# A change to a kernel

A Trainium2 kernel in raw Bass. Each change is traced through the code before it is run; then its result is given, and at the end why.

## The inputs

From the reference program:

~~~python
D_MODEL = 1024
BATCH = 1
SEQ = 256
DEPTH = 1
N_MEM = 256
SSD_EXPAND = 2
D_INNER = SSD_EXPAND * D_MODEL
SSD_HEAD_DIM = 64
SSD_HEADS = D_INNER // SSD_HEAD_DIM
SSD_GROUPS = 4
SSD_STATE = 128
CONV_WIDTH = 4
SSD_CHUNK = 128
XBC_DIM = D_INNER + 2 * SSD_GROUPS * SSD_STATE
MLA_HEADS = 16
QK_NOPE_DIM = 64
QK_ROPE_DIM = 32
QK_HEAD_DIM = QK_NOPE_DIM + QK_ROPE_DIM
V_HEAD_DIM = 64
Q_LORA_RANK = 384
KV_LORA_RANK = 256
ROPE_THETA = 10000.0
Q_BLOCK = 128
XA_HEADS = 4
XA_HEAD_DIM = D_MODEL // XA_HEADS
N_EXPERT_GROUPS = 4
EXPERTS_PER_GROUP = 8
N_EXPERTS = N_EXPERT_GROUPS * EXPERTS_PER_GROUP
TOP_K = 2
D_EXPERT = 256
RMS_EPS = 1e-6
IN_SPLITS = (D_INNER, XBC_DIM, SSD_HEADS, Q_LORA_RANK, KV_LORA_RANK, QK_ROPE_DIM, D_MODEL, D_MODEL)
IN_PROJ_DIM = D_INNER + XBC_DIM + SSD_HEADS + Q_LORA_RANK + KV_LORA_RANK + QK_ROPE_DIM + 2 * D_MODEL
PLE_DIM = 256
MIX_WIDTH = D_MODEL
HG_WIDTH = D_MODEL // 2
HG_HEADS = 4
HG_DK = HG_WIDTH // HG_HEADS
HG_CHUNK = 64
def setup_inputs(seed=0):
    out = dict(first_inputs(seed))
    for name, value in second_inputs(seed + 1).items():
        if name != "x":
            out[name + "_2"] = value
    return out
def setup_inputs(seed=0):
    import zlib
    import numpy as np
    out = dict(_drawn_inputs(seed))
    spreads = {}
    factors = {'ssd_norm': 3.183,
     'q_a_norm': 8.0,
     'kv_a_norm': 4.364,
     'norm_xattn': 5.792,
     'norm_mem': 3.575,
     'b_router_group': 22.523,
     'b_router_expert': 25.839,
     'hg_out_norm_2': 2.814,
     'norm_moe': 6.75,
     'sb_out_norm_2': 2.807}
    for name, (base, spread) in spreads.items():
        noise = np.random.default_rng([zlib.crc32(name.encode()), seed]).standard_normal(out[name].shape)
        drawn = base * np.exp(spread * noise) if base else spread * noise
        out[name] = jnp.asarray(drawn.astype(out[name].dtype))
    for name, factor in factors.items():
        out[name] = (out[name] * factor).astype(out[name].dtype)
    return out
~~~

## The kernel

This version passes the check below. Parts that the changes do not touch are left out, as marked.

~~~python
import numpy as np
import concourse.bass as bass
from concourse import mybir
F32 = mybir.dt.float32
F32R = mybir.dt.float32r
I32 = mybir.dt.int32
U8 = mybir.dt.uint8
ALU = mybir.AluOpType
ACT = mybir.ActivationFunctionType
AX = mybir.AxisListType
KB = 1024
NEG = -1.0e30
EPS = 1e-6
NRAW = 4
NSPL = 3
PIECE = 2048
CAP = 64
def flat(x):
    if x is None:
        return []
    if isinstance(x, list):
        return [t for y in x for t in flat(y)]
    return [x]
class Prog:
    ENGINES = ("pe", "act", "dve", "pool", "sp")
    def __init__(self, part):
        self.part = part
        self.q = {e: [] for e in self.ENGINES}
        self.held = {e: [] for e in self.ENGINES}
        self.end = {}
        self.count = {}
        self.table = self.TABLES[ACT.Ln if part in ("start", "end") else ACT.Silu]
        self.tables = {0: self.table}
    TABLES = {ACT.Ln: "natural_log_exp_and_others", ACT.Exp: "natural_log_exp_and_others",
              ACT.Silu: "silu_and_others", ACT.Sigmoid: "sigmoid_and_others", ACT.Sin: "silu_and_others"}
    def put(self, e, fn, after, chain=True):
        waits = flat(after) + self.held[e]
        self.held[e] = []
        if chain and e in ("act", "dve", "pool") and e in self.end:
            waits.append((e, self.end[e], self.part))
        self.end[e] = len(self.q[e])
        self.q[e].append((fn, waits, None))
        return e, len(self.q[e]) - 1, self.part
    def dma(self, out, in_, sem, after=None, eng="sp"):
        waits = flat(after) + self.held[eng]
        self.held[eng] = []
        self.count[sem] = self.count.get(sem, 0) + 16
        self.q[eng].append((lambda e: e.dma_start(out, in_), waits, sem))
        return "dma", sem, self.count[sem]
    def last(self):
        return [(e, self.end[e], self.part) for e in ("pe", "act", "dve", "pool") if e in self.end]
    def barrier(self):
        for e in ("pe", "act", "dve", "pool"):
            self.held[e] += [t for t in self.last() if t[0] != e]
    def act(self, out, in_, func, after=None, chain=True, **kw):
        table = self.TABLES.get(func, self.table)
        if table != self.table:
            self.table = self.tables[len(self.q["act"])] = table
        return self.put("act", lambda e: e.activation(out, in_, func, **kw), after, chain)
    def tt(self, out, a, b, op, after=None, chain=True):
        return self.put("dve", lambda e: e.tensor_tensor(out, a, b, op), after, chain)
    def ts(self, out, a, s1, s2, op0, op1=None, after=None):
        if op1 is None:
            return self.put("dve", lambda e: e.tensor_scalar(out, a, s1, None, op0), after)
        return self.put("dve", lambda e: e.tensor_scalar(out, a, s1, s2, op0, op1), after)
    def stt(self, out, a, s, b, op0, op1, after=None, chain=True):
        return self.put("dve", lambda e: e.scalar_tensor_tensor(out=out, in0=a, scalar=s, in1=b, op0=op0, op1=op1), after, chain)
    def red(self, out, a, op, after=None):
        return self.put("dve", lambda e: e.tensor_reduce(out, a, AX.X, op), after)
    def copy(self, out, a, after=None):
        return self.put("dve", lambda e: e.tensor_copy(out, a), after)
    def mm(self, out, lhsT, rhs, start=True, stop=True, after=None, loose=False):
        return self.put("pe", lambda e: e.matmul(out, lhsT, rhs, start=start, stop=stop, skip_group_check=loose), after)
    def tr(self, out, in_, ident, after=None):
        return self.put("pe", lambda e: e.transpose(out, in_, ident), after)
# ... lines 76 to 125 left out
class Weights:
    def __init__(self, P, raw, hi, lo, seq):
        self.P, self.raw, self.hi, self.lo, self.seq = P, raw, hi, lo, seq
        self.base, self.slots = 0, len(hi)
        self.rec = []
        self.nload = self.nsplit = self.i = 0
        self.limit = len(seq) if seq is not None else 0
        self.split_tok, self.load_tok, self.free_tok = {}, {}, {}
    def _load(self, j):
        views, n = self.seq[j][:2]
        s = j % NRAW
        tok = None
        for off, a, b, v in views:
            dst = self.raw[s][:, off:off + a * b].rearrange("p (a b) -> p a b", a=a) if len(views) == 1 else None
            if dst is None:
                tot = sum(x[2] for x in views)
                dst = self.raw[s][:, 0:a * tot].rearrange("p (a b) -> p a b", a=a)[:, :, off:off + b]
            tok = self.P.dma(dst, v, f"w{s}", after=self.split_tok.get(j - NRAW))
        self.load_tok[j] = tok
    def _split(self, j):
        n, maps = self.seq[j][1:]
        s, d = j % NRAW, (j - self.base) % self.slots
        raw, hi, lo = self.raw[s], self.hi[d], self.lo[d]
        for dst, src in maps or [(lambda x: x[:, 0:n], lambda x: x[:, 0:n])]:
            t = self.P.act(dst(hi), src(raw), ACT.Copy, after=[self.load_tok[j], self.free_tok.get(j - self.slots)], chain=False)
            self.split_tok[j] = self.P.tt(dst(lo), src(raw), dst(hi).bitcast(F32), ALU.subtract,
                                          after=[t, self.load_tok[j], self.free_tok.get(j - self.slots)], chain=False)
    def preload(self):
        while self.nload < NRAW:
            self._load(self.nload)
            self.nload += 1
    def ahead(self, most=None):
        stop = self.limit if most is None else min(self.limit, self.nsplit + most)
        while self.nsplit < stop and self.nsplit < self.i + self.slots and \
                (self.nsplit < self.slots or self.nsplit - self.slots in self.free_tok):
            while self.nload < len(self.seq) and self.nload <= self.nsplit:
                self._load(self.nload)
                self.nload += 1
            self._split(self.nsplit)
            self.nsplit += 1
        while self.nload < len(self.seq) and self.nload - NRAW < self.nsplit:
            self._load(self.nload)
            self.nload += 1
    def next(self, views, maps=None, out=None):
        kt, cols = views[0][1], sum(v[2] for v in views)
        n = kt * cols
        assert n <= PIECE
        self.rec.append((views, n, maps))
        if self.seq is None:
            i = self.i
            self.i += 1
            self.free_tok[i] = None
            d = 0
            tok = None
        else:
            i = self.i
            self.ahead()
            self.i += 1
            d = (i - self.base) % self.slots
            tok = self.split_tok[i]
        n = out or n
        assert n <= PIECE
        h = self.hi[d][:, 0:n].rearrange("p (a b) -> p a b", a=kt)
        l = self.lo[d][:, 0:n].rearrange("p (a b) -> p a b", a=kt)
        return h, l, tok, i
    def free(self, i, tok):
        self.free_tok[i] = tok
    def state(self):
        return self.nload, self.nsplit, self.i, dict(self.load_tok)
    def enter(self, P, state, limit, hi, lo):
        self.P, self.limit = P, limit
        self.nload, self.nsplit, self.i, load = state
        self.hi, self.lo, self.base, self.slots = hi, lo, self.i, len(hi)
        self.load_tok = dict(load)
        self.split_tok = {j: None for j in range(self.nsplit)}
        self.free_tok = {j: None for j in range(self.i)}
class Banks:
    def __init__(self, P, banks):
        self.P, self.banks, self.i = P, banks, {}
        self.tok = [None] * len(banks)
    def get(self, among=None):
        among = tuple(among or range(len(self.banks)))
        i = self.i.get(among, 0)
        self.i[among] = i + 1
        b = among[i % len(among)]
        t, self.tok[b] = self.tok[b], None
        return b, self.banks[b], t
    def free(self, b, tok):
        self.tok[b] = flat(tok)
NCONST = 8
def constants():
# ... lines 217 to 234 left out
    for i in range(7):
        L = 2 << i
        same = (p[:, None] // L) == (p[None, :] // L)
        masks[:, i, :] = same & ((p[:, None] % L) < L // 2) & ((p[None, :] % L) >= L // 2)
    reset = np.tile((np.arange(1024) % 64 != 0).astype(np.float32)[None, :], (128, 1))
    slots = np.concatenate([np.tile(np.arange(256, dtype=np.float32)[None, :], (128, 1)),
                            (128 * np.arange(16)[None, :] + p[:, None]).astype(np.float32)], axis=1)
    return {"c_slots": slots, "c_mat": cst, "c_masks": masks.reshape(128, 7 * 128), "c_reset": reset}
def program(nc, I, out, parts, mem, seq, bounds, taps=None):
    P = parts["start"]
    W = Weights(P, mem["raw"], mem["hi"][:NSPL], mem["lo"][:NSPL], seq)
    W.limit = bounds[0]
    B = Banks(P, mem["ps"])
    ends = []
    def enter(name, state, limit, count, more=0):
        nonlocal P
        P = parts[name]
        P.count = dict(count)
        W.enter(P, state, limit, mem["hi"][:NSPL + more], mem["lo"][:NSPL + more])
        B.P = P
        B.tok = [None] * len(B.banks)
        busy[0] = None
    def tap(name, ap, after):
        if taps is not None:
            t = P.dma(taps[name], ap, "taps", after=after)
            for e in ("pe", "act", "dve"):
                P.held[e].append(t)
    def kp(v, kt):
        return v.rearrange("(k p) n -> p k n", p=128)
    XUh, XUl, H, T8, T8b = mem["XUh"], mem["XUl"], mem["H"], mem["T8"], mem["T8b"]
    cst, ones = mem["cst"], mem["ones"]
    ident = cst[:, 0:128]
    n_qk, n_sl, n_st, tri, perm = (cst[:, 128 * i:128 * (i + 1)] for i in range(1, 6))
    invf, iota = cst[:, 768:769], cst[:, 776:808]
# ... lines 269 to 271 left out
    R = mem["R"]
# ... lines 273 to 289 left out
    col, at = {}, 0
# ... lines 291 to 293 left out
        col[name] = vec[:, at:at + n]
# ... lines 295 to 316 left out
    P.put("pool", lambda e: e.tensor_copy(masks[:, :], mraw[:, :]), [t_c])
    def split(h, l, src, after):
        t = P.act(h, src, ACT.Copy, after=after)
        return P.tt(l, src, h.bitcast(F32), ALU.subtract, after=[t] + flat(after))
    busy = [None]
    def norm_steps(res, src, nt, D, gain, dst, after, ng=1):
# ... lines 323 to 331 left out
        k0, k1 = cuts[0]
# ... lines 333 to 338 left out
        b, ps, tf = B.get()
# ... lines 340 to 346 left out
        for k0, k1 in cuts:
# ... lines 348 to 351 left out
        busy[0] = t2
    def norm(*args):
        res = []
        finish(norm_steps(res, *args))
        return res
    class Ready(list):
        pass
    def norm_split_steps(ready, src, nt, D, gain, h, l, after, ng=1):
        res = []
        yield from norm_steps(res, src, nt, D, gain, T8b, after, ng)
        for k0, k1, t in res:
            busy[0] = split(h[:, k0:k1, :], l[:, k0:k1, :], T8b[:, k0:k1, :], [t])
            ready += [busy[0]] * (k1 - k0)
    def norm_split(*args):
        ready = Ready()
        finish(norm_split_steps(ready, *args))
        return ready
    def triple(ps, h, l, xh, xl, kt, first, last, after, k0=0, loose=False, hl=None):
        tiles = next((x for x in after if isinstance(x, Ready) and len(x) == kt), None)
        after = [x for x in after if x is not tiles]
        for k in range(kt):
            st, sp = first and k == 0, last and k == kt - 1
            t = tiles[k] if tiles else None
            P.mm(ps, h(k), xh(k), st, False, after=[after, t], loose=loose)
            P.mm(ps, h(k), xl(k), False, False, loose=loose)
            t = P.mm(ps, l(k), xh(k), False, sp, loose=loose)
        return t
    side = []
    def advance():
        if side:
            try:
                next(side[0])
            except StopIteration:
                side.pop(0)
    def finish(gen=None):
        if gen is not None:
            for _ in gen:
                pass
        while gen is None and side:
            advance()
    def linear(w, c0, ncol, xh, xl, kt, ready, evac, k_cols=256):
        for c in range(c0, c0 + ncol, k_cols):
            h, l, tw, i = W.next([(0, kt, k_cols, kp(w, kt)[:, :, c:c + k_cols])])
            b, ps, tf = B.get()
            nt = k_cols // 128
            for j in range(nt):
                t = triple(ps[:, 256 * j:256 * j + 256], lambda k: h[:, k, 128 * j:128 * j + 128],
                           lambda k: l[:, k, 128 * j:128 * j + 128], lambda k: xh[:, k, :], lambda k: xl[:, k, :],
                           kt, True, True, [tw, tf, ready])
            W.free(i, t)
            B.free(b, evac((c - c0) // 128, nt, ps[:, 0:256 * nt].rearrange("p (t n) -> p t n", t=nt), t))
            advance()
    def linear_tok(w, c0, ncol, xh, xl, kt, ready, evac):
        for c in range(c0, c0 + ncol, 256):
            h, l, tw, i = W.next([(0, kt, 256, kp(w, kt)[:, :, c:c + 256])])
            b, ps, tf = B.get()
            for j in range(2):
                t = triple(ps[:, 256 * j:256 * j + 256], lambda k: xh[:, k, 128 * j:128 * j + 128],
                           lambda k: xl[:, k, 128 * j:128 * j + 128], lambda k: h[:, k, :], lambda k: l[:, k, :],
                           kt, True, True, [tw, tf, ready])
            W.free(i, t)
            B.free(b, evac(c - c0, ps[:, :].rearrange("p (t n) -> p t n", t=2), t))
            advance()
    def transposes(dst, srcs, after):
        toks = []
        for g in range(0, len(srcs), 4):
            b, ps, tf = B.get()
            n = min(4, len(srcs) - g)
            for j in range(n):
                t = P.tr(ps[:, 128 * j:128 * j + 128], srcs[g + j], ident, after=[after, tf, t_id])
            t = P.copy(dst(g, n), ps[:, 0:128 * n].rearrange("p (a n) -> p a n", a=n), after=[t])
            B.free(b, t)
            toks.append(t)
        return toks[-1]
    for d0 in range(0, 8, 2):
        b, ps, tf = B.get()
# ... lines 428 to 432 left out
    t_h = t
    b, ps, tf = B.get()
# ... lines 435 to 453 left out
    h, l, tw, i = W.next([(0, 8, 32, kp(w_in, 8)[:, :, 5120:5152])], rep4, 1024)
    b, ps, tf = B.get()
# ... lines 456 to 471 left out
    def ev_lora(f, n, ps, t, base):
        for j in range(n):
            d, k = dest[base + j]
            t = P.copy(d[:, k, :], ps[:, j, :], after=[t])
        return t
    linear(w_in, 5152, 512, xh, xl, 8, t_u, lambda f, n, ps, t: ev_lora(f, n, ps, t, f))
    b, ps, tf = B.get()
    for j, (c, n, m) in enumerate(((5664, 128, None), (5792, 32, rep4))):
        h, l, tw, i = W.next([(0, 8, n, kp(w_in, 8)[:, :, c:c + n])], m, 1024)
# ... lines 481 to 488 left out
    b, ps, tf = B.get()
# ... lines 490 to 504 left out
    TWO = 2.0 * np.pi
# ... lines 506 to 509 left out
    MAGIC = 12582912.0
# ... lines 511 to 521 left out
    BT, CT = R("BT", [128, 4, 256], F32, 0), R("CT", [128, 4, 256], F32, 4 * KB)
# ... lines 523 to 530 left out
    def silus():
        for dst, i, x, t in late_silu:
            acc_tok[i] = P.act(dst, x, ACT.Silu, after=[t], chain=False)
        late_silu.clear()
        return list(acc_tok)
# ... lines 536 to 563 left out
    M = R("M", [128, 2, 8, 128], F32, 64 * KB)
    CE = R("CE", [128, 8, 128], F32, 72 * KB)
# ... lines 566 to 568 left out
    CB = R("CB", [128, 2, 128], F32, 20 * KB)
# ... lines 570 to 573 left out
    def gate_y(g):
        sz = (T8, T8b)[g][:, :, :]
        t = P.act(sz, sz, ACT.Silu, after=[t_sz[0]])
        return P.tt(xs[:, 8 * g:8 * g + 8, :], xs[:, 8 * g:8 * g + 8, :], sz, ALU.mult, after=[t, t_ys[0]])
    def ssd_steps():
        t_y = t_pe = None
        b, ps, tf = B.get()
# ... lines 581 to 653 left out
    def ev_z(f, n, ps, t):
        t_sz[0] = P.act((T8, T8b)[f // 8][:, f % 8:f % 8 + n, :], ps, ACT.Copy, after=[t, last_acc])
        return t_sz[0]
# ... lines 657 to 663 left out
    def ya_steps():
        t = gate_y(1)
        for g in range(0, 16, 8):
            yield from norm_split_steps(t_ya, xs[:, g:g + 8, :], 4, 512, col["ssd_norm"][:, g:g + 8],
                                        YAh[:, g:g + 8, :], YAl[:, g:g + 8, :], [t], 2)
    side.append(ya_steps())
    advance()
    G = R("G", [128, 8, 256], F32, 0)
    t_g = [None]
    def ev_gate(f, n, ps, t):
        t_g[0] = P.act(G[:, f:f + n, :], ps, ACT.Copy, after=[t, t_ys[0]])
        return t_g[0]
    linear(w_in, 5824, 1024, xh, xl, 8, t_u, ev_gate)
    def ev_ssd(f, n, ps, t):
        t_g[0] = P.tt(G[:, f:f + n, :], G[:, f:f + n, :], ps, ALU.mult, after=[t, t_g0])
        return t_g[0]
# ... lines 680 to 701 left out
        h, l, tw, i = W.next([(0, 3, 384, kp(wq, 3)[:, :, 384 * q:384 * q + 384])], qmap)
        h, l = (x.rearrange("p a b -> p (a b)") for x in (h, l))
        b, ps, tf = B.get()
# ... lines 705 to 707 left out
        t2 = P.act(qn[:, 2 * q:2 * q + 2, :], ps[:, :].rearrange("p (a n) -> p a n", a=2), ACT.Copy, after=[t])
        B.free(b, t2)
        b, ps, tf = B.get()
# ... lines 711 to 718 left out
        b, ps, tf = B.get()
# ... lines 720 to 730 left out
        h, l, tw, i = W.next([(0, 2, 1024, kp(wkv, 2)[:, :, 1024 * q:1024 * q + 1024])], kvmap)
# ... lines 732 to 761 left out
    SC = 96.0 ** -0.5
# ... lines 763 to 832 left out
    def ev_gate2(f, n, ps, t):
        t_g[0] = P.act(G2[:, f:f + n, :], ps, ACT.Copy, after=[t, t_rope])
        return t_g[0]
# ... lines 836 to 841 left out
    def ev_mla(f, n, ps, t):
        t = P.tt(G2[:, f:f + n, :], G2[:, f:f + n, :], ps, ALU.mult, after=[t, t_g0])
        t2 = P.tt(G[:, f:f + n, :], G[:, f:f + n, :], G2[:, f:f + n, :], ALU.add, after=[t_gs])
        t_mx.extend([split(MXh[:, f:f + n, :], MXl[:, f:f + n, :], G[:, f:f + n, :], [t2])] * n)
        return t
    t_mx = Ready()
    linear(I["w_mla_out"][0], 0, 1024, OAh, OAl, 8, t_oa, ev_mla)
    def ev_res(f, n, ps, t):
        t_g[0] = P.tt(H[:, f:f + n, :], H[:, f:f + n, :], ps, ALU.add, after=[t])
        return t_g[0]
# ... lines 852 to 855 left out
    def mem_steps():
        for d0 in range(0, 8, 2):
            b, ps, tf = B.get()
            for j in range(4):
                t = P.tr(ps[:, 128 * j:128 * j + 128], memin[:, j % 2, (d0 + j // 2) * 128:(d0 + j // 2 + 1) * 128],
                         ident, after=[t_mem, tf])
            t = P.act(memT[:, d0:d0 + 2, :], ps[:, :].rearrange("p (a n) -> p a n", a=2), ACT.Copy, after=[t])
            B.free(b, t)
        yield from norm_split_steps(t_mm, memT, 8, 1024, col["norm_mem"], MMh[:, :, :], MMl[:, :, :], [t])
    side.append(mem_steps())
    linear(I["w_o"][0], 0, 1024, MXh, MXl, 8, t_mx, ev_res)
    t_h = t_g[0]
# ... lines 868 to 875 left out
    def ev_to(dst):
        def ev(f, n, ps, t):
            t_g[0] = P.act(dst[:, f:f + n, :], ps, ACT.Copy, after=[t])
            return t_g[0]
        return ev
    def ev_tok(dst):
        def ev(c, ps, t):
            t_g[0] = P.act(dst[:, :, c:c + 256], ps, ACT.Copy, after=[t])
            return t_g[0]
        return ev
# ... lines 886 to 890 left out
    PXT = [R(f"PXT{j}", [128, 4, 256], F32, (40 + 4 * j) * KB) for j in range(2)]
    OXh, OXl = R("OXh", [128, 8, 256], F32R, 0), R("OXl", [128, 8, 256], F32R, 8 * KB)
    toks = []
    for j in range(2):
# ... lines 895 to 899 left out
        for r in range(2):
            t2 = P.ts(Px[j][:, 2 * r:2 * r + 2, :], bs[r][1][:, :].rearrange("p (a n) -> p a n", a=2), 1.0 / 16, None, ALU.mult, after=[t])
            B.free(bs[r][0], t2)
        sj = sm[:, 64 * j:64 * j + 64]
        P.red(sj[:, 0:4], Px[j][:, :, :], ALU.max)
        t = P.ts(sj[:, 8:12], sj[:, 0:4], -1.0, None, ALU.mult)
        for hd in range(4):
            t2 = P.act(Px[j][:, hd, :], Px[j][:, hd, :], ACT.Exp, after=[t], bias=sj[:, 8 + hd:9 + hd], accum_out=sj[:, 16 + hd:17 + hd])
        P.put("dve", lambda e, sj=sj: e.reciprocal(sj[:, 24:28], sj[:, 16:20]), [t2])
        toks.append(P.tt(Px[j][:, :, :], Px[j][:, :, :], sj[:, 24:28].unsqueeze(2).broadcast_to([128, 4, 256]), ALU.mult))
    t_ox = Ready()
    linear_tok(I["w_xkv"][0], 1024, 1024, MMh, MMl, 8, t_mm, ev_tok(v2))
    t_v2 = t_g[0]
    for mj in range(2):
        for r in range(2):
            b, ps, tf = B.get()
            for a in range(2):
                for j in range(2):
                    t = P.tr(ps[:, 256 * a + 128 * j:256 * a + 128 * j + 128], Px[j][:, 2 * r + a, 128 * mj:128 * mj + 128], ident, after=[toks, tf])
            t_px = P.act(PXT[mj][:, 2 * r:2 * r + 2, :], ps[:, :].rearrange("p (a n) -> p a n", a=2), ACT.Copy, after=[t])
            B.free(b, t_px)
    for hd in range(4):
        b, ps, tf = B.get()
        for e in range(2):
            for mj in range(2):
                t = P.mm(ps[:, 256 * e:256 * e + 256], v2[:, mj, 256 * hd + 128 * e:256 * hd + 128 * e + 128],
                         PXT[mj][:, hd, :], mj == 0, mj == 1, after=[t_px, t_v2, tf])
        t_ox += 2 * [split(OXh[:, 2 * hd:2 * hd + 2, :], OXl[:, 2 * hd:2 * hd + 2, :], ps[:, :].rearrange("p (a n) -> p a n", a=2), [t])]
        B.free(b, t_ox[-1])
    linear(I["w_xo"][0], 0, 1024, OXh, OXl, 8, t_ox, ev_res)
    t_h = t_g[0]
    tap("h2", H[:, :, :], t_h)
    t_xt = norm_split(H, 8, 1024, col["norm_moe"], XUh[:, :, :], XUl[:, :, :], [t_h])
    CBt = R("CBt", [128, 32, 256], F32, 0)
    lg = R("lg", [128, 2, 40], F32, 32 * KB)
    rt = R("rt", [128, 256], F32, 31 * KB)
    comb = R("comb", [128, 2, 128], F32, 33 * KB)
    combT = R("combT", [128, 256], F32, 34 * KB)
    h, l, tw, i = W.next([(0, 8, 4, kp(I["w_router_group"][0], 8)), (4, 8, 32, kp(I["w_router_expert"][0], 8))])
    b, ps, tf = B.get()
    for j in range(2):
        t = triple(ps[:, 64 * j:64 * j + 36], lambda k: XUh[:, k, 128 * j:128 * j + 128], lambda k: XUl[:, k, 128 * j:128 * j + 128],
                   lambda k: h[:, k, :], lambda k: l[:, k, :], 8, True, True, [tw, tf, t_xt])
    W.free(i, t)
    t = P.tt(lg[:, :, 0:36], ps[:, 0:128].rearrange("p (a n) -> p a n", a=2)[:, :, 0:36],
             brt[:, 0:36].unsqueeze(1).broadcast_to([128, 2, 36]), ALU.add, after=[t, t_c])
    B.free(b, t)
    tap("lg", lg[:, :, 0:36], t)
    def first_of(dst, v, mx, n, s):
        P.tt(dst, v, mx.unsqueeze(2).broadcast_to([128, 2, n]), ALU.is_equal)
        P.ts(s, dst, -1000.0, 1000.0, ALU.mult, ALU.add)
        P.tt(s, s, iota[:, 0:n].unsqueeze(1).broadcast_to([128, 2, n]), ALU.add)
        P.red(rt[:, 254:256], s, ALU.min)
        return P.tt(dst, iota[:, 0:n].unsqueeze(1).broadcast_to([128, 2, n]),
                    rt[:, 254:256].unsqueeze(2).broadcast_to([128, 2, n]), ALU.is_equal)
    slots = R("slots", [128, 272], F32, 38 * KB)
    flag = mem["flag"]
    posrow = R("posrow", [128, 2, 256], F32, 36 * KB)
    ohs = R("ohs", [128, 2, 2, 32], F32, 40 * KB)
    sel = R("sel", [128, 2, 32], F32, 41 * KB)
    strict = R("strict", [128, 128], F32, 42 * KB)
    rk = R("rk", [128, 2, 64], F32, 43 * KB)
    t_slots = P.dma(slots[:, :], I["c_slots"], "slots", after=P.last())
    P.put("dve", lambda e: e.memset(comb[:, :, :], 0.0), None)
    P.tt(strict[:, :], ones[:, :], tri, ALU.subtract)
    XTh, XTl = R("XTh", [128, 2, 1024], F32R, 0), R("XTl", [128, 2, 1024], F32R, 8 * KB)
    turned_x = []
    for j in range(2):
        for q in range(2):
            b, ps, tf = B.get()
            for r in range(4):
                t = P.tr(ps[:, 128 * r:128 * r + 128], T8b[:, 4 * q + r, 128 * j:128 * j + 128], ident, after=[tf, t_xt])
            turned_x.append((b, XTh[:, j, 512 * q:512 * q + 512], XTl[:, j, 512 * q:512 * q + 512], ps[:, :], t))
    def pair(i):
        return rt[:, 2 * i:2 * i + 2]
    def eight(i):
        return rt[:, 16 * i:16 * i + 16].rearrange("p (j n) -> p j n", j=2)
    def wide(x, n):
        return x.unsqueeze(2).broadcast_to([128, 2, n])
    gl, el = lg[:, :, 0:4], lg[:, :, 4:36]
    gm, gs, gw, m1, m2, dl, w1, w2 = (pair(i) for i in range(8))
    og, s4, e4 = (rt[:, 16 + 8 * i:24 + 8 * i].rearrange("p (j n) -> p j n", j=2) for i in range(3))
    ein, o1, o2, s8, ea = (eight(i) for i in range(3, 8))
    big = rt[:, 128:192].rearrange("p (j g e) -> p j g e", j=2, g=4)
    P.red(gm, gl, ALU.max)
    t = P.tt(e4, gl, wide(gm, 4), ALU.subtract)
    t_e = P.act(e4, e4, ACT.Exp, after=[t])
    first_of(og, gl, gm, 4, s4)
    P.tt(big, el.rearrange("p j (g e) -> p j g e", g=4), og.unsqueeze(3).broadcast_to([128, 2, 4, 8]), ALU.mult)
    P.red(ein, big.rearrange("p j g e -> p j e g"), ALU.add)
    P.red(m1, ein, ALU.max)
# ... lines 991 to 993 left out
    first_of(o2, ea, m2, 8, s8)
    t = P.tt(dl, m2, m1, ALU.subtract)
    t_w = P.act(w2, dl, ACT.Exp, after=[t])
    for k, o in enumerate((o1, o2)):
        P.tt(ohs[:, :, k, :].rearrange("p j (g e) -> p j g e", g=4), o.unsqueeze(2).broadcast_to([128, 2, 4, 8]),
             og.unsqueeze(3).broadcast_to([128, 2, 4, 8]), ALU.mult)
    t_sel = P.tt(sel[:, :, :], ohs[:, :, 0, :], ohs[:, :, 1, :], ALU.add)
    P.red(gs, e4, ALU.add, after=[t_e])
    P.put("dve", lambda e: e.reciprocal(gw, gs), None)
    P.ts(m1, w2, 1.0, None, ALU.add, after=[t_w])
    P.put("dve", lambda e: e.reciprocal(w1, m1), None)
    P.tt(w1, w1, gw, ALU.mult)
    P.tt(w2, w2, w1, ALU.mult)
    P.tt(comb[:, :, 0:32], ohs[:, :, 0, :], wide(w1, 32), ALU.mult)
    P.tt(rk[:, :, 32:64], ohs[:, :, 1, :], wide(w2, 32), ALU.mult)
    P.tt(comb[:, :, 0:32], comb[:, :, 0:32], rk[:, :, 32:64], ALU.add)
    b, ps, tf = B.get()
    P.mm(ps[:, 0:32], strict[:, :], sel[:, 0, :], after=[t_sel, tf])
    P.mm(ps[:, 32:64], ones[:, :], sel[:, 0, :], True, False)
    P.mm(ps[:, 32:64], strict[:, :], sel[:, 1, :], False, True)
    P.mm(ps[:, 64:96], ones[:, :], sel[:, 0, :], True, False)
    t = P.mm(ps[:, 64:96], ones[:, :], sel[:, 1, :], False, True)
    P.stt(rk[:, :, 0:32], iota.unsqueeze(1).broadcast_to([128, 2, 32]), 64.0, ps[:, 0:64].rearrange("p (j n) -> p j n", j=2),
          ALU.mult, ALU.add, after=[t])
    P.red(rt[:, 253:254], ps[:, 64:96], ALU.max)
    B.free(b, P.copy(flag[:, 0:1], rt[:, 253:254]))
    for k in range(2):
        P.tt(rk[:, :, 32:64], ohs[:, :, k, :], rk[:, :, 0:32], ALU.mult)
        t = P.red(comb[:, :, 32 + k:33 + k], rk[:, :, 32:64], ALU.add)
    b, ps, tf = B.get()
    for j in range(2):
        t2 = P.tr(ps[:, 128 * j:128 * j + 128], comb[:, j, :], ident, after=[t, tf])
    t = P.copy(combT[:, :], ps[:, 0:256], after=[t2])
    B.free(b, t)
    tap("combT", combT[0:32, :], t)
    b, ps, tf = B.get()
    for k in range(2):
        t2 = P.mm(ps[:, 256 * k:256 * k + 256], ident[0:64, 32 + k:33 + k].broadcast_to([64, 128]), combT[0:64, :], after=[t, tf])
    t = P.copy(posrow[:, :, :], ps[:, :].rearrange("p (a n) -> p a n", a=2), after=[t2])
    B.free(b, t)
    for b, h, l, ps, t in turned_x:
        B.free(b, split(h, l, ps, [t]))
    def gated(pfx, steps, xh, xl, ready, group):
        nb = 2 * group
        hs = [R(f"{pfx}hs{j}", [128, 2, 256], F32, (40 + 2 * j) * KB) for j in range(nb)]
        ah = [R(f"{pfx}ah{j}", [128, 2, 256], F32R, (40 + 2 * (nb + j)) * KB) for j in range(nb)]
        al = [R(f"{pfx}al{j}", [128, 2, 256], F32R, (40 + 2 * (2 * nb + j)) * KB) for j in range(nb)]
        ybanks = [B.banks[4 + j] for j in range(4)]
        yfree = flat([B.tok[4 + j] for j in range(4)])
        n = len(steps)
        used = [None] * nb
        def up(e):
            g, u, _, scale, ts = steps[e]
            res = []
            for w in (g, u):
                h, l, tw, i = W.next([(0, 8, 256, kp(w, 8))])
                b, ps, tf = B.get(range(4))
                for j in range(2):
                    t = triple(ps[:, 256 * j:256 * j + 256], lambda k: h[:, k, 128 * j:128 * j + 128],
                               lambda k: l[:, k, 128 * j:128 * j + 128], lambda k: xh[:, k, :], lambda k: xl[:, k, :],
                               8, True, True, [tw, tf, ready])
                W.free(i, t)
                res.append((b, ps[:, :].rearrange("p (a n) -> p a n", a=2), t))
            s = e % nb
            (bg, pg, tg), (bu, pu, tu) = res
            t = P.act(hs[s][:, :, :], pg, ACT.Silu, after=[tg, used[s]])
            B.free(bg, t)
            t = P.tt(hs[s][:, :, :], hs[s][:, :, :], pu, ALU.mult, after=[t, tu])
            B.free(bu, t)
            if scale is not None:
                t = P.tt(hs[s][:, :, :], hs[s][:, :, :], scale.unsqueeze(1).broadcast_to([128, 2, 256]), ALU.mult, after=[ts])
            return split(ah[s][:, :, :], al[s][:, :, :], hs[s][:, :, :], [t, used[s]])
        def down(e, ta):
            h, l, tw, i = W.next([(0, 2, 1024, kp(steps[e][2], 2))])
            s = e % nb
            for d in range(8):
                ps = ybanks[d // 2][:, 256 * (d % 2):256 * (d % 2) + 256]
                for k in range(2):
                    st, sp = e == 0 and k == 0 and d % 2 == 0, e == n - 1 and k == 1
                    c = slice(128 * d, 128 * d + 128)
                    P.mm(ps, h[:, k, c], ah[s][:, k, :], st, False, after=[tw, ta, yfree], loose=True)
                    P.mm(ps, h[:, k, c], al[s][:, k, :], False, False, loose=True)
                    t = P.mm(ps, l[:, k, c], ah[s][:, k, :], False, sp, loose=True)
            W.free(i, t)
            used[s] = t
            return t
        ta = {e: up(e) for e in range(group)}
        for e0 in range(0, n, group):
            for e in range(e0 + group, min(e0 + 2 * group, n)):
                ta[e] = up(e)
            for e in range(e0, min(e0 + group, n)):
                t = down(e, ta[e])
        return [y[:, :].rearrange("p (a n) -> p a n", a=2) for y in ybanks], t
    wg, wu, wd = I["w_exp_gate"][0], I["w_exp_up"][0], I["w_exp_down"][0]
    def add_y(ys, t):
        for j in range(4):
            P.tt(H[:, 2 * j:2 * j + 2, :], H[:, 2 * j:2 * j + 2, :], ys[j], ALU.add, after=[t], chain=False)
    def dense():
        for q in range(16):
            b, ps, tf = B.get()
            for j in range(2):
                e = 2 * q + j
                t2 = P.mm(ps[:, 256 * j:256 * j + 256], ident[0:32, e:e + 1].broadcast_to([32, 128]), combT[0:32, :], after=[t, tf])
            t_cb = P.act(CBt[:, 2 * q:2 * q + 2, :], ps[:, :].rearrange("p (a n) -> p a n", a=2), ACT.Copy, after=[t2])
            B.free(b, t_cb)
        add_y(*gated("moe", [(wg[e], wu[e], wd[e], CBt[:, e, :], t_cb) for e in range(32)], XUh, XUl, None, 2))
    def sparse():
        Pg = [R(f"Pg{i}", [128, 2, 256], F32R, (16 + 2 * i) * KB) for i in range(2)]
        PT = [R(f"PT_{i}", [128, 256], F32R, (20 + i) * KB) for i in range(2)]
        ah = [R(f"spah{i}", [128, 2, 128], F32R, (22 + i) * KB) for i in range(4)]
        al = [R(f"spal{i}", [128, 2, 128], F32R, (26 + i) * KB) for i in range(4)]
        hs = [R(f"sphs{i}", [128, 256], F32, (34 + i) * KB) for i in range(2)]
        pg = R("pgrp", [128, 8, 2, 2], F32, 30 * KB)
        wsl = R("wsl", [128, 16], F32, 30 * KB + 512)
        eq = [R(f"speq{i}", [128, 256], F32, (31 + i) * KB) for i in range(2)]
        Xgh = [R(f"Xgh{i}", [128, 8, 256], F32R, (40 + 16 * i) * KB) for i in range(2)]
        Xgl = [R(f"Xgl{i}", [128, 8, 256], F32R, (48 + 16 * i) * KB) for i in range(2)]
        Yh = [XUh[:, 4 * i:4 * i + 4, :].rearrange("p a n -> p (a n)") for i in range(2)]
        Yl = [XUl[:, 4 * i:4 * i + 4, :].rearrange("p a n -> p (a n)") for i in range(2)]
        iota256, sid = slots[:, 0:256], slots[:, 256:272]
        ybanks = [B.banks[4 + j] for j in range(4)]
        dbanks = [None, None]
        for i in range(4):
            o = 64 * (1 - i % 2)
            for x in (ah[i], al[i]):
                t_z = P.ts(x[:, :, o:o + 64], ones[:, 0:128].rearrange("p (a n) -> p a n", a=2), 0.0, None, ALU.mult,
                           after=[t_slots])
        for g in range(8):
            t_pg = P.ts(pg[:, g, :, :], comb[:, :, 32:34], -256.0 * g, None, ALU.add)
        used = [None] * 4
        ready = {}
        def gather(g):
            s = g % 2
            for j in range(2):
                P.ts(eq[j][:, :], iota256, pg[:, g, j, 0:1], None, ALU.is_equal)
                t = P.stt(Pg[s][:, j, :], iota256, pg[:, g, j, 1:2], eq[j][:, :], ALU.is_equal, ALU.add, after=used)
            yield
            b, ps, tf = B.get((2, 3))
            for r in range(2):
                for j in range(2):
                    t2 = P.mm(ps[:, 2 * r:2 * r + 2], Pg[s][:, j, 128 * r:128 * r + 128].bitcast(F32),
                              comb[:, j, 4 * g + 2 * r:4 * g + 2 * r + 2], j == 0, j == 1, after=[t, tf])
            for r in range(2):
                for o in range(2):
                    p = slice(64 * o, 64 * o + 64)
                    t3 = P.act(wsl[p, 2 * g + r:2 * g + r + 1], ps[p, 2 * r + o:2 * r + o + 1], ACT.Copy, after=[t2])
            B.free(b, t3)
            toks = [t3]
            for q in range(4):
                for x, X in ((XTh, Xgh), (XTl, Xgl)):
                    b, ps, tf = B.get((2, 3))
                    for r in range(2):
                        for j in range(2):
                            k = 2 * q + r
                            t2 = P.mm(ps[:, 256 * r:256 * r + 256], x[:, j, 128 * k:128 * k + 128], Pg[s][:, j, :],
                                      j == 0, j == 1, after=[t, tf])
                    v = ps[:, :].rearrange("p (a n) -> p a n", a=2)
                    t3 = P.act(X[s][:, 2 * q:2 * q + 2, :], v, ACT.Copy, after=[t2])
                    B.free(b, t3)
                    toks.append(t3)
                    yield
            ready[g] = toks
        def up(e):
            g, s, p = e // 4, (e // 4) % 2, e // 2
            c = slice(128 * (p % 2), 128 * (p % 2) + 128)
            b, ps, tf = B.get((0, 1))
            for n, w in enumerate((wg[e], wu[e])):
                h, l, tw, i = W.next([(0, 8, 256, kp(w, 8))])
                t = triple(ps[:, 256 * n:256 * n + 256], lambda k: Xgh[s][:, k, c], lambda k: Xgl[s][:, k, c],
                           lambda k: h[:, k, :], lambda k: l[:, k, :], 8, True, True, [tw, tf, ready[g]])
                W.free(i, t)
            r = slice(64 * (e % 2), 64 * (e % 2) + 64)
            x = hs[p % 2]
            t = P.act(x[r, :], ps[r, 0:256], ACT.Silu, after=[t, turned[p % 2]])
            t = P.stt(x[r, :], x[r, :], wsl[r, p:p + 1], ps[r, 256:512], ALU.mult, ALU.mult, after=[t, ready[g]])
            B.free(b, t)
            return t
        turned = [None, None]
        def turn(p, t):
# ... lines 1173 to 1176 left out
            v = ps[:, 0:256].rearrange("p (a n) -> p a n", a=2)
            own = [((2 * p + o) % 4, slice(64 * o, 64 * o + 64)) for o in range(2)]
            for u, c in own:
                t3 = P.act(ah[u][:, :, c], v[:, :, c], ACT.Copy, after=[t2, used[u]])
            for u, c in own:
                t3 = P.tt(al[u][:, :, c], v[:, :, c], ah[u][:, :, c].bitcast(F32), ALU.subtract, after=[t3, used[u]])
            B.free(b, t3)
            return t3
        def down(e, ta):
            h, l, tw, i = W.next([(0, 2, 1024, kp(wd[e], 2))])
            u, odd = e % 4, e % 2 == 1
            if not odd:
                dbanks[:] = [B.get((2, 3)) for _ in range(2)]
            for f in range(2):
                c = slice(512 * f, 512 * f + 512)
                for k in range(2):
                    ps = dbanks[f][1][:, :]
                    P.mm(ps, ah[u][:, k, :], h[:, k, c], not odd and k == 0, False, after=[tw, ta, t_z, dbanks[f][2]])
                    P.mm(ps, al[u][:, k, :], h[:, k, c], False, False)
                    t = P.mm(ps, ah[u][:, k, :], l[:, k, c], False, odd and k == 1)
            W.free(i, t)
            used[u] = t
            return t
        back = [None, None]
        def leave(p, t):
            s = p % 2
            P.ts(eq[0][:, :], posrow[:, 0, :], sid[:, p:p + 1], None, ALU.is_equal)
            P.stt(PT[s][:, :], posrow[:, 1, :], sid[:, p:p + 1], eq[0][:, :], ALU.is_equal, ALU.add, after=[back[s]])
            for f in range(2):
                c = slice(512 * f, 512 * f + 512)
                td = split(Yh[s][:, c], Yl[s][:, c], dbanks[f][1][:, :], [t, back[s]])
                B.free(dbanks[f][0], td)
            return td
        def scatter(p, t):
            s = p % 2
            for d in range(8):
                ps = ybanks[d // 2][:, 256 * (d % 2):256 * (d % 2) + 256]
                c = slice(128 * d, 128 * d + 128)
                P.mm(ps, Yh[s][:, c], PT[s][:, :], p == 0 and d % 2 == 0, False, after=[t], loose=True)
                t2 = P.mm(ps, Yl[s][:, c], PT[s][:, :], False, p == 15, loose=True)
            back[s] = t2
            return t2
        def step():
            if not work:
                return
            try:
                next(work[0])
            except StopIteration:
                work.pop()
        work = [gather(0)]
        while work:
            step()
        up(0)
        tu, late = up(1), None
        for p in range(16):
            if p % 2 == 0 and p < 14:
                work.append(gather(p // 2 + 1))
                step()
            if p < 15:
                up(2 * p + 2)
            step()
            ta = turn(p, tu)
            if p < 15:
                tu = up(2 * p + 3)
            while len(work) > 0:
                step()
            if late:
                scatter(*late)
# ... lines 1245 to 1252 left out
    after_sparse, n_sparse = W.state(), dict(P.count)
    if seq is None:
        W.rec = W.rec[:state[2]]
    enter("dense", state, bounds[1], count, 1)
# ... lines 1257 to 1259 left out
    enter("end", W.state(), bounds[2], P.count)
    t_h = None
    t_h = [x[2] for x in norm(H, 8, 1024, col["norm_final"], H, [t_h])]
    if seq is not None:
        W.ahead(1)
    tap("h3", H[:, :, :], t_h)
    reset = R("reset", [128, 1024], F32, 70 * KB)
    t_reset = P.dma(reset[:, :], I["c_reset"], "reset", after=P.last())
    t_u2 = Ready()
    steps = norm_split_steps(t_u2, H, 8, 1024, col["attn_pre_norm_2"], XUh[:, :, :], XUl[:, :, :], [t_h])
    next(steps)
    if seq is not None:
        W.ahead(1)
    finish(steps)
    w2 = I["w_in_2"][0]
# ... lines 1275 to 1278 left out
    def ev_f(dst, func):
        def ev(f, n, ps, t):
            t_g[0] = P.act(dst[:, f:f + n, :], ps, func, after=[t])
            return t_g[0]
        return ev
# ... lines 1284 to 1296 left out
    OO = R("OO", [128, 8, 256], F32, 40 * KB)
    oh, osb = OO[:, 0:4, :], OO[:, 4:8, :]
    t_o = []
    def hgrn_steps():
# ... lines 1301 to 1311 left out
        P.stt(a(e2), a(hz), 0.0, a(e1), ALU.min, ALU.subtract, after=[t])
# ... lines 1313 to 1320 left out
        P.tt(a(e3), a(e3), a(e2), ALU.add, after=[t])
# ... lines 1322 to 1333 left out
        def build(lv):
            L = 2 << lv
            m = L // 2
            X = Xs[lv % 2]
# ... lines 1338 to 1365 left out
        def scores(lv):
            X = Xs[lv % 2]
# ... lines 1368 to 1410 left out
    def flat4(x):
        return x[:, 0:6, :].rearrange("p a n -> p (a n)").rearrange("p (a n) -> p a n", a=4)
# ... lines 1413 to 1440 left out
        b, ps, tf = B.get()
# ... lines 1442 to 1460 left out
    def mi_steps():
        res = []
        yield from norm_steps(res, OO, 4, 512, vec[:, i0:i0 + 8], T8b, [t_o, P.last()], 2)
        yield
        t_hg[0] = P.act(a(hg), a(hg), ACT.Silu, after=[t_g[0]])
        t = P.tt(T8b[:, 0:4, :], T8b[:, 0:4, :], a(hg), ALU.mult, after=[t_hg[0]])
        t_mi.extend([split(MIh[:, 0:4, :], MIl[:, 0:4, :], T8b[:, 0:4, :], [t])] * 4)
        t_mi.extend([split(MIh[:, 4:8, :], MIl[:, 4:8, :], T8b[:, 4:8, :], [res[1][2]])] * 4)
        busy[0] = t_mi[4]
# ... lines 1470 to 1475 left out
    def post(src, gain, after):
        for k0, k1, t in norm(src, 8, 1024, gain, T8b, after):
            busy[0] = t = P.tt(H[:, k0:k1, :], H[:, k0:k1, :], T8b[:, k0:k1, :], ALU.add)
        return t
    t_h = post(mx, col["attn_post_norm_2"], [t_g[0]])
# ... lines 1481 to 1490 left out
        t2 = P.copy(ff[:, 2 * j:2 * j + 2, :], ys[j], after=[t])
        B.free(4 + j, t2)
    t_h = post(ff, col["ffn_post_norm_2"], [t2])
    tap("h5", H[:, :, :], t_h)
    t_p = P.dma(pin[:, :, :], I["p_2"][0, 0].rearrange("(t p) d -> p t d", p=128), "p", after=[t_u3])
    b, ps, tf = B.get()
# ... lines 1497 to 1502 left out
    pg = R("pg", [128, 8, 256], F32, 60 * KB)
    linear(I["ple_gate_2"][0], 0, 1024, XUh, XUl, 8, t_hx, ev_f(pg, ACT.Sigmoid))
    t_pg = t_g[0]
    def ev_ple(f, n, ps, t):
        t = P.tt(pg[:, f:f + n, :], pg[:, f:f + n, :], ps, ALU.mult, after=[t, t_pg])
        t_g[0] = P.tt(H[:, f:f + n, :], H[:, f:f + n, :], pg[:, f:f + n, :], ALU.add, after=[t_h])
        return t
    linear(I["ple_proj_2"][0], 0, 1024, PTh, PTl, 2, t_pt, ev_ple, k_cols=256)
    t_h = t_g[0]
# ... lines 1512 to 1521 left out
def build(nc, I, out, taps=None):
# ... lines 1523 to 1525 left out
    def sb(name, shape, dt, offset=None):
        n = 1
        for s in shape[1:]:
            n *= s
        n *= 1 if dt == U8 else 4
        if offset is None:
            offset = at[0]
            at[0] += (n + 63) // 64 * 64
        return nc.alloc_sbuf_tensor_at(name, shape, dt, offset=offset)
# ... lines 1535 to 1538 left out
    mem["XUh"], mem["XUl"] = sb("XUh", [128, 8, 256], F32R), sb("XUl", [128, 8, 256], F32R)
    mem["H"] = sb("H", [128, 8, 256], F32)
# ... lines 1541 to 1545 left out
    mem["ones"] = sb("ones", [128, 128], F32)
# ... lines 1547 to 1559 left out
    def R(name, shape, dt, offset):
        if name not in made:
            n = 4
            for s in shape[1:]:
                n *= s
            assert offset + n <= size, (name, offset + n, size)
            made[name] = sb(name, shape, dt, rbase + offset)
        return made[name]
    mem["R"] = R
    mem["posi"] = R("posi", [128, 256], I32, 18 * KB)
    mem["ps"] = [nc.alloc_psum_tensor(f"ps{i}", [128, 512], F32) for i in range(8)]
# ... lines 1571 to 1575 left out
    sems = {n: nc.alloc_semaphore(f"s_{n}") for n in [e + n for n in names for e in Prog.ENGINES[:4]] + sorted(total)}
    runs = {n: p.emit(nc, sems) for n, p in parts.items()}
    flag = mem["flag"]
    def run(name, e):
        runs["start"](name, e)
        most = e.value_load(flag[0:1, 0:1])
        with e.If(most > CAP):
            runs["dense"](name, e)
        with e.If(most <= CAP):
            runs["sparse"](name, e)
        runs["end"](name, e)
    with nc.Block() as block:
        @block.tensor
        def _(e):
            run("pe", e)
        @block.scalar
        def _(e):
            run("act", e)
        @block.vector
        def _(e):
            run("dve", e)
        @block.gpsimd
        def _(e):
            run("pool", e)
        @block.sync
        def _(e):
            run("sp", e)
            for n in ("out", "taps"):
                if n in total:
                    e.wait_ge(sems[n], total[n])
def kernel(**inputs):
    import concourse.bacc as bacc
    from concourse.bass_utils import run_bass_kernel_spmd
    nc = bacc.Bacc("TRN2", target_bir_lowering=False, num_devices=1)
    arrays = {f"in_{k}": np.ascontiguousarray(v) for k, v in inputs.items()}
    arrays.update({f"in_{k}": v for k, v in constants().items()})
    aps = {k[3:]: nc.dram_tensor(k, a.shape, mybir.dt.from_np(a.dtype), kind="ExternalInput").ap() for k, a in arrays.items()}
    out = nc.dram_tensor("out_0", (1, 256, 1024), F32, kind="ExternalOutput").ap()
    build(nc, aps, out)
    r = run_bass_kernel_spmd(nc, [arrays], core_ids=[0])
    return r.results[0]["out_0"]
~~~

## The check

Each version is built for the chip and then run in the instruction-level simulator with its race detector on. The run must end, and the outputs must be finite and agree with the reference within bounds. A version can fail by a data race, a semaphore race, a deadlock, NaN or inf, wrong values, a read of memory that it has not written, or a refusal by the build. The simulator fills memory that was never written with NaN and refuses most reads of bytes that still belong to an earlier tile.

## Change 1, to the kernel above

~~~diff
--- before.py
+++ after.py
@@ -926,21 +926,25 @@
                          PXT[mj][:, hd, :], mj == 0, mj == 1, after=[t_px, t_v2, tf])
         t_ox += 2 * [split(OXh[:, 2 * hd:2 * hd + 2, :], OXl[:, 2 * hd:2 * hd + 2, :], ps[:, :].rearrange("p (a n) -> p a n", a=2), [t])]
         B.free(b, t_ox[-1])
+    wr = R("wr", [128, 8, 36], F32, 46 * KB)
+    for c, n, name in ((0, 4, "w_router_group"), (4, 32, "w_router_expert")):
+        t_wr = P.dma(wr[:, :, c:c + n], kp(I[name][0], 8), "router", after=P.last())
     linear(I["w_xo"][0], 0, 1024, OXh, OXl, 8, t_ox, ev_res)
     t_h = t_g[0]
     tap("h2", H[:, :, :], t_h)
-    t_xt = norm_split(H, 8, 1024, col["norm_moe"], XUh[:, :, :], XUl[:, :, :], [t_h])
+    t_xt, t_x8 = Ready(), []
+    norm8 = norm(H, 8, 1024, col["norm_moe"], T8b, [t_h])
+    for k0, k1, t in norm8:
+        t_x8.append(t)
     CBt = R("CBt", [128, 32, 256], F32, 0)
     lg = R("lg", [128, 2, 40], F32, 32 * KB)
     rt = R("rt", [128, 256], F32, 31 * KB)
     comb = R("comb", [128, 2, 128], F32, 33 * KB)
     combT = R("combT", [128, 256], F32, 34 * KB)
-    h, l, tw, i = W.next([(0, 8, 4, kp(I["w_router_group"][0], 8)), (4, 8, 32, kp(I["w_router_expert"][0], 8))])
     b, ps, tf = B.get()
     for j in range(2):
-        t = triple(ps[:, 64 * j:64 * j + 36], lambda k: XUh[:, k, 128 * j:128 * j + 128], lambda k: XUl[:, k, 128 * j:128 * j + 128],
-                   lambda k: h[:, k, :], lambda k: l[:, k, :], 8, True, True, [tw, tf, t_xt])
-    W.free(i, t)
+        for k in range(8):
+            t = P.mm(ps[:, 64 * j:64 * j + 36], T8b[:, k, 128 * j:128 * j + 128], wr[:, k, :], k == 0, k == 7, after=[t_wr, tf, t_x8])
     t = P.tt(lg[:, :, 0:36], ps[:, 0:128].rearrange("p (a n) -> p a n", a=2)[:, :, 0:36],
              brt[:, 0:36].unsqueeze(1).broadcast_to([128, 2, 36]), ALU.add, after=[t, t_c])
     B.free(b, t)
@@ -969,7 +973,9 @@
             b, ps, tf = B.get()
             for r in range(4):
                 t = P.tr(ps[:, 128 * r:128 * r + 128], T8b[:, 4 * q + r, 128 * j:128 * j + 128], ident, after=[tf, t_xt])
-            turned_x.append((b, XTh[:, j, 512 * q:512 * q + 512], XTl[:, j, 512 * q:512 * q + 512], ps[:, :], t))
+            c = slice(512 * q, 512 * q + 512)
+            t = P.act(XTh[:, j, c], ps[:, :], ACT.Copy, after=[t])
+            turned_x.append((b, XTl[:, j, c], ps[:, :], XTh[:, j, c], t))
     def pair(i):
         return rt[:, 2 * i:2 * i + 2]
     def eight(i):
@@ -1007,6 +1013,8 @@
     P.tt(comb[:, :, 0:32], ohs[:, :, 0, :], wide(w1, 32), ALU.mult)
     P.tt(rk[:, :, 32:64], ohs[:, :, 1, :], wide(w2, 32), ALU.mult)
     P.tt(comb[:, :, 0:32], comb[:, :, 0:32], rk[:, :, 32:64], ALU.add)
+    for k0, k1, t in norm8:
+        P.act(XUh[:, k0:k1, :], T8b[:, k0:k1, :], ACT.Copy, after=[t])
     b, ps, tf = B.get()
     P.mm(ps[:, 0:32], strict[:, :], sel[:, 0, :], after=[t_sel, tf])
     P.mm(ps[:, 32:64], ones[:, :], sel[:, 0, :], True, False)
@@ -1020,19 +1028,25 @@
     for k in range(2):
         P.tt(rk[:, :, 32:64], ohs[:, :, k, :], rk[:, :, 0:32], ALU.mult)
         t = P.red(comb[:, :, 32 + k:33 + k], rk[:, :, 32:64], ALU.add)
+    pg = R("pgrp", [128, 8, 2, 2], F32, 30 * KB)
+    P.ts(rk[:, 0, 0:8], iota[:, 0:8], -256.0, None, ALU.mult)
+    P.tt(pg[:, :, :, :], comb[:, :, 32:34].unsqueeze(1).broadcast_to([128, 8, 2, 2]),
+         rk[:, 0, 0:8].unsqueeze(2).unsqueeze(3).broadcast_to([128, 8, 2, 2]), ALU.add)
+    for b, l, ps, h, tx in turned_x:
+        B.free(b, P.tt(l, ps, h.bitcast(F32), ALU.subtract, after=[tx], chain=False))
+    for k0, k1, tx in norm8:
+        P.tt(XUl[:, k0:k1, :], T8b[:, k0:k1, :], XUh[:, k0:k1, :].bitcast(F32), ALU.subtract, after=P.last(), chain=False)
     b, ps, tf = B.get()
     for j in range(2):
         t2 = P.tr(ps[:, 128 * j:128 * j + 128], comb[:, j, :], ident, after=[t, tf])
-    t = P.copy(combT[:, :], ps[:, 0:256], after=[t2])
+    t = P.act(combT[:, :], ps[:, 0:256], ACT.Copy, after=[t2])
     B.free(b, t)
     tap("combT", combT[0:32, :], t)
     b, ps, tf = B.get()
     for k in range(2):
         t2 = P.mm(ps[:, 256 * k:256 * k + 256], ident[0:64, 32 + k:33 + k].broadcast_to([64, 128]), combT[0:64, :], after=[t, tf])
-    t = P.copy(posrow[:, :, :], ps[:, :].rearrange("p (a n) -> p a n", a=2), after=[t2])
+    t = P.act(posrow[:, :, :], ps[:, :].rearrange("p (a n) -> p a n", a=2), ACT.Copy, after=[t2])
     B.free(b, t)
-    for b, h, l, ps, t in turned_x:
-        B.free(b, split(h, l, ps, [t]))
     def gated(pfx, steps, xh, xl, ready, group):
         nb = 2 * group
         hs = [R(f"{pfx}hs{j}", [128, 2, 256], F32, (40 + 2 * j) * KB) for j in range(nb)]
@@ -1103,7 +1117,6 @@
         ah = [R(f"spah{i}", [128, 2, 128], F32R, (22 + i) * KB) for i in range(4)]
         al = [R(f"spal{i}", [128, 2, 128], F32R, (26 + i) * KB) for i in range(4)]
         hs = [R(f"sphs{i}", [128, 256], F32, (34 + i) * KB) for i in range(2)]
-        pg = R("pgrp", [128, 8, 2, 2], F32, 30 * KB)
         wsl = R("wsl", [128, 16], F32, 30 * KB + 512)
         eq = [R(f"speq{i}", [128, 256], F32, (31 + i) * KB) for i in range(2)]
         Xgh = [R(f"Xgh{i}", [128, 8, 256], F32R, (40 + 16 * i) * KB) for i in range(2)]
@@ -1113,19 +1126,12 @@
         iota256, sid = slots[:, 0:256], slots[:, 256:272]
         ybanks = [B.banks[4 + j] for j in range(4)]
         dbanks = [None, None]
-        for i in range(4):
-            o = 64 * (1 - i % 2)
-            for x in (ah[i], al[i]):
-                t_z = P.ts(x[:, :, o:o + 64], ones[:, 0:128].rearrange("p (a n) -> p a n", a=2), 0.0, None, ALU.mult,
-                           after=[t_slots])
-        for g in range(8):
-            t_pg = P.ts(pg[:, g, :, :], comb[:, :, 32:34], -256.0 * g, None, ALU.add)
         used = [None] * 4
         ready = {}
         def gather(g):
             s = g % 2
             for j in range(2):
-                P.ts(eq[j][:, :], iota256, pg[:, g, j, 0:1], None, ALU.is_equal)
+                P.ts(eq[j][:, :], iota256, pg[:, g, j, 0:1], None, ALU.is_equal, after=[t_slots])
                 t = P.stt(Pg[s][:, j, :], iota256, pg[:, g, j, 1:2], eq[j][:, :], ALU.is_equal, ALU.add, after=used)
             yield
             b, ps, tf = B.get((2, 3))
@@ -1224,8 +1230,15 @@
             except StopIteration:
                 work.pop()
         work = [gather(0)]
+        step()
+        if seq is not None:
+            W.ahead(2)
         while work:
             step()
+        for i in range(4):
+            o = 64 * (1 - i % 2)
+            for x in (ah[i], al[i]):
+                t_z = P.ts(x[:, :, o:o + 64], ones[:, 0:128].rearrange("p (a n) -> p a n", a=2), 0.0, None, ALU.mult)
         up(0)
         tu, late = up(1), None
         for p in range(16):
~~~

### Trace

1. The hunks, in order.
 - a: adds `wr` (R region, 46 KB, [128,8,36]), filled by two DMAs on a new semaphore "router".
 - b: replaces `norm_split` by `norm` into T8b, leaves `t_xt` an empty Ready, and collects tokens in `t_x8`.
 - c: removes the router piece from `W`. Fp32 matmuls of T8b by `wr` replace it, in one PSUM bank.
 - d: `XTh` is copied by ACT directly after the transposes, and the `turned_x` tuple is reordered.
 - e: ACT fills `XUh`. DVE later fills `XTl` and `XUl`.
 - f: `pgrp` moves into the start part as one broadcast add through `rk[:, 0, 0:8]`.
 - g: the `combT` and `posrow` copies go from DVE to ACT.
 - h: in `sparse`, `t_slots` moves to `gather`, the zero fills move behind `gather(0)`, and `W.ahead(2)` is added.

2. `wr`: does it land on live bytes? It takes 8*36*4 = 1152 bytes, 46 KB to 47.125 KB, inside PXT1 (44 to 48 KB). PXT1's readers are the `P.mm(... PXT[mj][:, hd, :]` matmuls and its writer is ACT. The DMA has `after=P.last()`, placed after the hd loop, so it waits for the last PE, ACT and DVE instructions. `ohs` (40), `sel` (41), `strict` (42) and `rk` (43 KB, 512 bytes) stop below 46 KB. The bytes survive to the router matmuls.

3. Can the wait on "router" pass early? The DMAs bring the count to 16, then 32. `t_wr` is the second token, value 32. The Trainium skill's DMA page warns that intermediate values show nothing about which bytes have landed; 32 is the sum of both full increments, so both have. Columns 0:4 and 4:36 are disjoint, and each source keeps a contiguous last dim (4 and 32 floats). SP waits only on tokens queued earlier, so no cycle arises.

4. Router matmuls: lhsT is `T8b[:, k, 128j:128j+128]`, rhs `wr[:, k, :]`, out [128,36] at column 0 or 64. Trips are k=0 start, k=3 neither, k=7 stop. j=1's start clears the bank's bits only after j=0's group has closed, and the data stays, as the Trainium skill's PSUM page states. T8b is already used as a plain fp32 operand in `split` and `P.tr`. Full fp32 products replace three split products, so logits move only by rounding. `t_x8` carries every norm token.

5. With `t_xt` empty, can the transposes read T8b too early? They wait only on `tf`. They follow the router matmuls on PE's queue, however, and those waited on all of `t_x8`. The waits have been met before any transpose issues. No other printed line needs `t_xt`; dense passes `None` as ready.

6. `turned_x`: the append is `(b, XTl, ps, XTh, t)` and the loop is `for b, l, ps, h, tx`; the fields match. XTh at 0 to 8 KB covers OXh. OXh's PE reads ended before `t_h`, on which the norm, the transposes and thus the ACT copy depend. `P.tt(l, ps, h.bitcast(F32), ...)` has one PSUM input and waits on `tx`. Those DVE instructions are unchained, but they share no bytes with the instructions in front.

7. Bank reuse: `get` hands out a bank with no wait if it is not yet freed. Starting at router bank r, the turned banks are r+1 to r+4, rank r+5, combT r+6, posrow r+7, modulo 8. No bank repeats in this stretch, so the held ones are safe.

8. `XUh`/`XUl`: ACT copies T8b on the norm tokens. For XUl, DVE has `after=P.last()`. ACT's last entry there is the final XUh copy, because no ACT instruction stands between. The old XUh contents were last read by PE well before `t_h`.

9. Is `t` still right where it is reused? The added `for k0, k1, t in norm8` sets it, but `t = P.mm(ps[:, 64:96], ...)` overwrites it before `stt`. The later loops use `tx`, so `t` is still the last `P.red` into `comb` at the combT transposes. Before, the final `turned_x` loop left a PE token in `t` for `dense`; now it is the posrow ACT token, later than combT's. `pg` is rebound at `R("pg", ...)` only after `sparse` has been traced.

10. `pgrp`: [8,2,2] out. Input one is `comb[:, :, 32:34]` repeated over g; input two is -256*g from `iota[:, 0:8]`, repeated over j and k. For g=0, 3, 7 it adds 0, -768, -1792, the old constants, given iota counts from 0 as its use in `64.0 * iota + rank` requires. Rank matches `big`, partition plus three dims. `rk[:, 0, 0:8]` was last read in the k loop, and DVE is chained. Bytes 30 KB to 30 KB+128 stay clear of `wsl` at +512 and of `rt` at 31 KB.

11. combT and posrow on ACT: PSUM in, SBUF out, fp32, legal. The posrow matmul waits on the ACT token. In `sparse`, `leave` reads posrow on DVE with no explicit token; formerly DVE wrote it. By then DVE has waited on ACT's Silu in `up` and on ACT copies in `turn`, which lie behind posrow on ACT's strict FIFO. The read is ordered.

12. Could sparse PE writes hit posrow's bank while ACT reads it? `gather(0)` matmuls into bank 2 or 3 wait on DVE's `Pg` and a `tf` of None after `enter`. No printed DVE instruction waits on the posrow copy. Closure needs a join between parts, which lies in `emit`, `build` or lines 1245-1252. A printed sign of joining is the "end" part, which starts with `t_h = None` and norms H although `add_y` wrote it just before. The decisive lines are left out, so no fault can be asserted.

13. Slots wait: `eq` now has `after=[t_slots]`. The later `stt` reads and `sid` in `leave` follow on the same queue. The zero fills read only `ones`, so losing the wait costs nothing.

14. Zero fills: buffer i zeros columns `64 * (1 - i % 2)`, while `turn` writes the half `64*o` with o = u % 2. The halves are disjoint. `down` waits on `t_z`, the last of the chained fills, and PE reads both halves only there. `gather` never touches 22 to 30 KB.

15. `W.ahead(2)` raises nsplit by at most two, bounded by `limit` and by `self.i + self.slots`. Freed predecessors are present through `free_tok = {j: None for j in range(self.i)}`. Its ACT and DVE instructions need loads queued earlier. Dropping the router piece shortens the recorded `seq` consistently, since `rec` is built by the same `next` calls.

16. Weighing: the traced reads, banks, values and semaphores close. The riskiest new access is the ACT read of posrow's bank at the part boundary, which no printed line closes and no printed line breaks. The riskiest one closed in print is the T8b transposes without `t_xt`, closed by `after=[t_wr, tf, t_x8]` ahead of them on PE. The forecast is a pass, with a data race at the part boundary as the main residue.

Verdict before the run: it passes the check (chance of passing: 77 in 100).

### Result

The version passed the check.

## Why change 1 passed

A near version failed with a data race:

~~~text
RaceCondition: Single-core race (core 0)
READ(slots_140) without proper synchronization with prior op WRITE(slots_140) that updates s_slots to 16, but this READ only waited on s_slots >= 0. The prior op is SDMA packets on HWDGE queue of SP (qSPDynamicHW) engines 0,1,2,3,4,5,6,7,8,9,10,11,12,13,14,15 (#101 on engine 0).
Prior Instruction I-20712 :  SP DMACopy wait:S[s_dvestart]>=387 out=[dt.float32@slots_140_set:[[272, 128], [1, 272]]] in=[dt.float32@in_c_slots_set:[[272, 128], [1, 272]]] queue=qSPDynamicHW mode=Copy oob_is_err=True cce_op=AluOpType.bypass single_packet=False ant_dge_precooked=True  update:S[s_slots]+=16
[cut]
~~~

From that version to this one:

~~~diff
--- before.py
+++ after.py
@@ -1132,5 +1132,5 @@
             s = g % 2
             for j in range(2):
-                P.ts(eq[j][:, :], iota256, pg[:, g, j, 0:1], None, ALU.is_equal)
+                P.ts(eq[j][:, :], iota256, pg[:, g, j, 0:1], None, ALU.is_equal, after=[t_slots])
                 t = P.stt(Pg[s][:, j, :], iota256, pg[:, g, j, 1:2], eq[j][:, :], ALU.is_equal, ALU.add, after=used)
             yield
~~~

The easiest place to break is the load of `slots`. SP writes it by `t_slots = P.dma(slots[:, :], I["c_slots"], "slots", after=P.last())`. In the kernel before the change, DVE met that DMA's semaphore at the head of `sparse`: the zero fills carried `after=[t_slots]` and stood before `gather(0)`. DVE runs its queue in order, so every later read of `iota256` and `sid` was covered.

The change moves the fills behind `while work: step()` and drops their wait. The first DVE reader of `slots` is now `P.ts(eq[j][:, :], iota256, pg[:, g, j, 0:1], None, ALU.is_equal, after=[t_slots])` in `gather`. Its wait replaces the lost one. The following `stt` and the `sid` reads in `leave` come later on the same queue.

The near version lacks only that `after`. Its message names the write by "SP DMACopy" into `slots_140`, which updates `s_slots` to 16, and a read that "only waited on s_slots >= 0". The printed part cuts off the reader; it is likely this first `P.ts`.

The deciding rule stands in the message and in the Trainium skill's DMA page: data has landed only once the full increment has arrived. Here that is 16, from a single DMA.

On a chip. No chip run of this version is shown, and a pass in the simulator leaves that open.

The trace in hindsight. The forecast was right. Step 13 decided it: it names the new wait and lets the later readers follow on DVE's queue. Its words "losing the wait costs nothing" hold for the fills' own operands, since they read only `ones`; the near version shows what the wait did for `iota256`.

Recounted: `wr` is 1152 bytes and ends at 47.125 KB, the router count is 32, and the `pgrp` constants are 0, -768 and -1792.

Step 12's doubt about posrow's bank at the part boundary rested on left-out lines; the pass settles it for the simulator only. Step 16 ranked that doubt above the `slots` wait, the access the near version shows to be fragile.

To carry over. When a change moves or strips instructions that carried a DMA wait, find the first remaining reader of that buffer on the same engine and check that it now waits for the DMA's full count.
